# A change to a kernel

A Trainium2 kernel in raw Bass. Each change is traced through the code before it is run; then its result is given, and at the end why.

## The inputs

From the reference program:

~~~python
D_MODEL = 1024
BATCH = 1
SEQ = 256
DEPTH = 2
HEAD_DIM = 64
ATTN_SCALE = HEAD_DIM ** -0.5
ROPE_THETA = 10000.0
Q_BLOCK = 128
NEG_INF = -1e30
NORM_EPS = 1e-6
A_HEADS = D_MODEL // (4 * HEAD_DIM)
A_KV_HEADS = max(1, A_HEADS // 2)
A_WINDOW = 128
B_HEADS = D_MODEL // (4 * HEAD_DIM)
B_KV_HEADS = 1
CMP_STRIDE = 16
CMP_LEN = 2 * CMP_STRIDE
CMP_HIDDEN = 4 * HEAD_DIM
SLC_LEN = 64
SLC_TOPK = 16
NSA_WINDOW = 512
SLC_FORCED_SCORE = 1e9
C_HEAD_DIM = 128
C_HEADS = D_MODEL // (2 * C_HEAD_DIM)
CONV_WIDTH = 4
GDN_CHUNK = 64
D_FF_RAW = -(-8 * D_MODEL // 3)
D_FF = -(-D_FF_RAW // 256) * 256
A_Q = A_HEADS * HEAD_DIM
A_KV = A_KV_HEADS * HEAD_DIM
B_Q = B_HEADS * HEAD_DIM
B_KV = B_KV_HEADS * HEAD_DIM
B_GATES = 3 * B_HEADS
C_QK = C_HEADS * C_HEAD_DIM
MIX_WIDTH = A_Q + B_Q + C_QK
IN_SPLITS = (A_Q, A_KV, A_KV, B_Q, B_KV, B_KV, B_KV, B_KV, B_KV, B_KV, B_GATES, 3 * C_QK, C_QK, C_HEADS, C_HEADS)
IN_WIDTH = sum(IN_SPLITS)
N_HEADS = 16
A_HEADS_2 = 8
def setup_inputs(seed=0):
    out = dict(first_inputs(seed))
    for name, value in second_inputs(seed + 1).items():
        if name != "x":
            out[name + "_2"] = value
    return out
def setup_inputs(seed=0):
    import zlib
    import numpy as np
    out = dict(_drawn_inputs(seed))
    spreads = {}
    factors = {'attn_sinks': 5.828,
     'cmp_pe_k': 8.0,
     'cmp_pe_v': 3.861,
     'idx_k_norm_2': 3.211,
     'ffn_norm_2': 2.752,
     'conv_b_2': 2.769,
     'final_norm_2': 2.835}
    for name, (base, spread) in spreads.items():
        noise = np.random.default_rng([zlib.crc32(name.encode()), seed]).standard_normal(out[name].shape)
        drawn = base * np.exp(spread * noise) if base else spread * noise
        out[name] = jnp.asarray(drawn.astype(out[name].dtype))
    for name, factor in factors.items():
        out[name] = (out[name] * factor).astype(out[name].dtype)
    return out
~~~

## The kernel

This version passes the check below. Parts that the changes do not touch are left out, as marked.

~~~python
import concourse.bass as bass
from concourse import mybir
from contextlib import ExitStack
F32 = mybir.dt.float32
F32R = mybir.dt.float32r
ALU = mybir.AluOpType
ACT = mybir.ActivationFunctionType
AX = mybir.AxisListType
P = 128
S = 256
QT = S // P
D = 1024
KT = D // P
HD = 64
NG = 4
L1 = 2
DFF = 2816
FT = DFF // P
CH = 512
HALF = KT * CH // 2
AHEAD = 3
ADA_L = 6 * D // CH
ADA = L1 * ADA_L
ADA_FIRST = 2 * D // CH
SLOTS = 3
EPS = 1e-6
SCALE = HD ** -0.5
# ... lines 28 to 33 stand in the diff
NORM_AHEAD = 3
DEPTH = 3
# ... lines 36 to 51 left out
class Chain:
    def __init__(self, eng, sem):
        self.eng, self.sem, self.n = eng, sem, 0
    def mark(self, ins):
        self.n += 1
        ins.then_inc(self.sem, 1)
# ... lines 58 to 62 left out
def hybrid_then_mixture(nc, xT, c, vec1, vec2, consts, dist, table, ada, w_mix, w_tok, w_cmp, w_out, w_gu, w_dn,
                        even_in, even_tail, odd_in, w_o2, w_up2, w_dn2, y, bias_dram,
                        bias_wide):
    phases = {}
    halves = []
# ... lines 68 to 74 stand in the diff
                                 at=[], kinds=kinds, tile_event=[])
        for j, kind in enumerate(kinds):
            ends, tiles = KINDS[kind]
            e, n = count["event"], count["chunk"]
# ... lines 79 to 85 stand in the diff
            count["chunk"] += 1
        if kinds[0] == "down":
            u = ph["u0"]
            halves[u:u + 4] = [halves[u], halves[u + 2], halves[u + 1], halves[u + 3]]
        count["tile"] = ph["t0"] + len(ph["tile_event"])
        ph["u1"] = len(halves)
    def ada_chunks(n):
        for _ in range(n):
# ... lines 94 to 101 left out
    UP, DOWN, OUT = ["columns"] * 11, ["down"] * 8, ["columns"] * 2
    ada_chunks(ADA_FIRST)
# ... lines 104 to 110 stand in the diff
        phase(f"gu{l}", UP)
        phase(f"dn{l}", DOWN, FT * P // 2)
    phase("first", ["columns"])
    phase("tail", ["tail"], KT * TAILW)
    phase("even", ["columns", "columns", "tokens", "columns", "columns", "tokens", "columns"])
    phase("o0", OUT)
# ... lines 117 to 141 left out
    with ctx:
        def sb(name, shape):
            return ctx.enter_context(nc.sbuf_tensor(name, shape, F32))
        def sem(name):
            return ctx.enter_context(nc.semaphore(name))
        first_byte = (nc.sbuf_base + 31) // 32 * 32
        ring = sb("ring", [P, SLOTS, KT * CH])
# ... lines 149 to 166 left out
        small = sb("small", [P, 176])
# ... lines 168 to 182 left out
        w_lo = split_part("w_lo", "ring", 0, SLOTS, KT * CH)
# ... lines 184 to 186 left out
        w_hi = split_part("w_hi", "arena", 6656, AHEAD, HALF)
# ... lines 188 to 193 left out
        def view(at, *shape):
            size = 1
# ... lines 196 to 204 left out
        conv = view(3108, 12, S)
# ... lines 206 to 208 left out
        qn = view(3072, NCH, GD)
# ... lines 210 to 223 left out
        tok = pT[:, :, :, :].rearrange("p a t n -> p a (t n)").rearrange("p a (c n) -> p a c n", c=NCH)
# ... lines 225 to 234 left out
        raw = view(21056, 8, S)
# ... lines 236 to 238 left out
        xpe = view(16384, 2, CMP_PAIRS * 32).rearrange("p a (k n) -> p a k n", k=CMP_PAIRS)
# ... lines 240 to 256 left out
        bank = ctx.enter_context(nc.psum_tensor("bank", [P, 8, 512], F32))
# ... lines 258 to 267 left out
        def const(name):
            at, n = CN[name]
# ... lines 270 to 275 stand in the diff
            return ap.rearrange("p (m a) -> p m a", a=1).to_broadcast([ap.shape[0], ap.shape[1], n])
        first_in = sem("first_in")
# ... lines 278 to 285 left out
        gemm_ready = sem("gemm_ready")
        gemm_freed = sem("gemm_freed")
# ... lines 288 to 318 left out
        rot_ready = sem("rot_ready")
        rope_done = sem("rope_done")
# ... lines 321 to 326 stand in the diff
        kc_ps_ready = sem("kc_ps_ready")
        kc_ready = sem("kc_ready")
# ... lines 329 to 339 left out
        gt_ready = sem("gt_ready")
        gt_copied = sem("gt_copied")
# ... lines 342 to 379 left out
        dve_chain = sem("dve_chain")
# ... lines 381 to 391 left out
        LO, HI = slice(0, HD), slice(HD, P)
# ... lines 393 to 395 left out
        def hybrid_units(l):
            us = []
            for qt in range(QT):
                qs, w = slice(qt * P, qt * P + P), P * (qt + 1)
                rows = [(0, LO), (1, LO), (0, HI), (1, HI)]
# ... lines 401 to 430 left out
        def biased_units(q0, k0, v0, groups, bset, g0, sel, step=2):
            us = []
            for g in range(groups):
                for qt in range(QT):
                    qs, w = slice(qt * P, qt * P + P), P * (qt + 1)
                    rows = [(0, LO), (1, LO), (0, HI), (1, HI)]
# ... lines 437 to 463 left out
        def _(sp):
            sp.dma_start(c_in[:, :], c).then_inc(c_loaded, 16)
            def load(n, src, size):
                if n >= SLOTS:
                    kind, value = chunk_end[n - SLOTS]
                    sp.wait_ge(gemm_ready if kind == "event" else acc_ready, value)
                sp.dma_start(ring[:, n % SLOTS, 0:size], src).then_inc(slot_in[n % SLOTS], 16)
            def load_phase(name, src, per_chunk, size):
# ... lines 472 to 476 left out
                if turns > 1:
                    with sp.Fori(0, turns) as i:
                        for j in range(SLOTS):
                            sp.wait_ge(gemm_ready, i * (SLOTS * per_chunk) + e0 + per_chunk * (j + 1))
# ... lines 481 to 488 left out
            full = KT * CH
            def load_ada(m):
                load(ada_at[m], ada[m], full)
            for l in range(L1):
# ... lines 493 to 503 left out
                for j, at in enumerate(phases[f"conv{l}"]["at"]):
                    if l == j == 0:
                        kind, value = chunk_end[at - SLOTS]
                        sp.wait_ge(acc_ready, value)
                        sp.dma_start(ring[:, at % SLOTS, 0:HALF], w_mix[0][0][:, 0:HALF]).then_inc(half_in_first, 16)
# ... lines 509 to 511 left out
                    load(at, w_mix[l][j], full)
                    if l == 0 and j == 1:
                        for dst, src in ((cn[:, CN_FIRST:CNW], consts[:, CN_FIRST:CNW]),
                                         (v1[:, :, V1_FIRST:V1W], vec1[:, :, V1_FIRST:V1W])):
# ... lines 516 to 522 stand in the diff
                load_phase(f"out{l}", w_out[l], 0, full)
                if l == 0:
# ... lines 525 to 534 left out
            sp.wait_ge(gemm_freed, phases["first"]["t0"])
# ... lines 536 to 550 left out
        def _(pe):
            def chunk_in(n):
                pe.wait_ge(slot_in[n % SLOTS], 16 * (n // SLOTS + 1))
            def tile_free(name, j):
                t0 = phases[name]["t0"]
                if name.startswith(("tok", "in")):
                    pe.wait_ge(gemm_freed, t0 + j - 3)
                elif j >= 4:
                    pe.wait_ge(gemm_freed, t0 + j - 3)
# ... lines 560 to 568 stand in the diff
            def three(out, w_parts, x_parts, start, stop):
                (wh, wl), (xh, xl) = w_parts, x_parts
# ... lines 571 to 579 left out
            def normalised(first):
                def wait(k):
                    pe.wait_ge(h_ready, first + k + 1)
                return wait
            def first_tiles(w, src, ready):
                (wh, wl), (xh, xl) = w, src
                for k in range(KT):
# ... lines 587 to 589 left out
                    for m in range(2):
# ... lines 591 to 593 left out
                        if k == KT - 1:
                            last.then_inc(gemm_ready, 1)
            def token_tile(out, w, lo, hi, src, qt, k0=0, ks=KT):
                (wh, wl), (xh, xl) = w, src
                qs = slice(qt * P, qt * P + P)
                for k in range(ks):
# ... lines 600 to 618 stand in the diff
                        if u == 1 and m == 0:
                            channel_tile(out, w, m * P, src, 0, KT // 2)
                            half_in(u)
                            rest = [part_w[:, KT // 2:KT, :] for part_w in w]
# ... lines 623 to 629 stand in the diff
                    w = split_half(u, CH // 2)
                    for qt in range(QT):
                        if part == 0:
                            tile_free(name, j + qt)
                        last = token_tile(bank[:, (first_bank + j + qt) % 4, CH // 2 * part:CH // 2 * (part + 1)], w, 0, CH // 2,
# ... lines 635 to 640 stand in the diff
                        if 0 < k < KT - 2:
                            continue
# ... lines 643 to 654 left out
            def ada_dots(m):
                chunk_in(ada_at[m])
                w = ring[:, ada_at[m] % SLOTS, :].rearrange("p (k n) -> p k n", k=KT)
                for k in range(KT):
                    rows = slice(32 * (k % 4), 32 * (k % 4) + 32)
# ... lines 660 to 662 left out
            def half_dots(m, half):
# ... lines 664 to 669 left out
                for k in range(KT):
                    rows = slice(32 * (k % 4), 32 * (k % 4) + 32)
# ... lines 672 to 686 left out
            def scores(u):
# ... lines 688 to 690 left out
                else:
                    first = stages["hybrid0"][0] if u < stages["hybrid0"][1] else stages["hybrid1"][0]
# ... lines 693 to 697 left out
                    last = nc.tensor.matmul(bank[:, U["bank"] + s // 2, (s % 2) * S:(s % 2) * S + U["w"]],
                                            U["q"][s], U["k"][s], start=True, stop=True)
# ... lines 700 to 725 left out
            def group(l, j, srcs):
                if 2 <= j < 6:
                    pe.wait_ge(gt_copied, 13 * l + j - 1)
                elif 10 <= j < 13:
                    pe.wait_ge(gt_copied, 13 * l + j - 3)
# ... lines 731 to 733 left out
            def token_major(l, part):
                pe.wait_ge(silu_ready, 3 * l + part + 1)
                for cc in range(2):
                    group(l, 2 * part + cc, [conv[:, 4 * part + hd, cc * P:cc * P + P] for hd in range(GH)])
            def rotate(l, t):
                pe.wait_ge(gemm_freed, phases[f"in{l}"]["t0"] + t + 1)
                if t < 2:
                    pe.wait_ge(gt_copied, 13 * l + 6)
                else:
                    pe.wait_ge(rope_done, 7 * l + t - 1)
                nc.tensor.matmul(bank[:, 4 + t % 2, 0:S], const("rot"), raw[:, t, :], start=True, stop=True)\
                    .then_inc(rot_ready, 1)
# ... lines 746 to 753 left out
            def input_columns(l, ready):
# ... lines 755 to 764 left out
                for part in range(2):
                    u = phases[f"tok{l}"]["u0"] + part
                    half_in(u)
                    for qt in range(QT):
                        last = token_tile(bank[:, qt, 0:TOKW], split_half(u, TOKW), 0, TOKW, src, qt,
                                          KT // 2 * part, KT // 2)
                        if part == 1 or qt == QT - 1:
# ... lines 772 to 790 stand in the diff
                pe.wait_ge(xpe_ready, 2 * (l + 1))
                for kv in range(2):
                    nn = phases[f"cmp{l}"]["n0"] + kv
                    chunk_in(nn)
                    w = ring[:, nn % SLOTS, :].rearrange("p (k n) -> p k n", k=CMP_PAIRS)
                    for k in range(CMP_PAIRS):
                        rows = slice(32 * (k % 4), 32 * (k % 4) + 32)
                        last = nc.tensor.matmul(bank[rows, 6, S * kv:S * kv + S], xpe[:, kv, k, :], w[:, k, :],
                                                start=k < 4, stop=k >= CMP_PAIRS - 4, tile_position=(0, 32 * (k % 4)))
                    last.then_inc(gemm_ready, 1)
                pe.wait_ge(rope_done, 7 * (l + 1))
                scores(u0)
                pe.wait_ge(gemm_freed, phases[f"out{l}"]["t0"])
# ... lines 804 to 814 left out
                pe.wait_ge(gt_copied, 13 * (l + 1))
# ... lines 816 to 953 left out
            def up(name, n, m_next=None):
                ph = phases[name]
                u0, t0 = ph["u0"], ph["t0"]
# ... lines 957 to 1113 left out
            def even_layer(first):
                t0, h0 = phases["first"]["t0"], phases["first"]["u0"]
# ... lines 1116 to 1129 left out
                nc.tensor.matmul(bank[:, 6, 0:S], const("halves"), tmp[:, 0, :], start=True, stop=True)\
# ... lines 1131 to 1280 left out
        def _(act):
            ch = Chain(act, act_chain)
            def norm_squares(n, scale=None, shift=None):
# ... lines 1284 to 1288 left out
                for j in range(4):
                    if ph:
# ... lines 1291 to 1294 left out
                        if j == 3 and n in added:
                            nc.scalar.activation(std[:, 0:1], const("eps"), ACT.Sqrt)
                            for k in (KT - 2, KT - 1):
                                act.wait_ge(gemm_freed, ph["t0"] + k + 1)
                                nc.scalar.activation(h[:, k, :], x[:, k, :], ACT.Square).then_inc(sq_ready, 1)
                            continue
                        act.wait_ge(gemm_freed, ph["t0"] + 2 * j + 2)
                    nc.scalar.activation(h[:, 2 * j:2 * j + 2, :], x[:, 2 * j:2 * j + 2, :], ACT.Square)\
                        .then_inc(sq_ready, 1)
                    if scale is not None:
                        if j == 0 and shift is not None:
                            nc.scalar.activation(unscaled[:, :, S], shift, ACT.Copy).then_inc(unscaled_ready, 1)
# ... lines 1307 to 1316 left out
            def norm_high(n, shift=None):
                for k in range(KT):
# ... lines 1319 to 1321 left out
                    if shift is None:
                        ins = nc.scalar.activation(hi_T[:, k, :], h[:, k, :], ACT.Copy)
                    else:
                        ins = nc.scalar.activation(hi_T[:, k, :], h[:, k, :], ACT.Identity, bias=shift[:, k:k + 1])
                    ins.then_inc(h_hi_ready, 1)
# ... lines 1327 to 1340 stand in the diff
                if u == 0:
                    act.wait_ge(half_in_first, 16)
                else:
                    act.wait_ge(slot_in[slot], 16 * (halves[u][0] // SLOTS + 1))
                at = piece * HALF // 2
                nc.scalar.activation(w_hi[:, u, at:at + HALF // 2], ring[:, slot, u * HALF + at:u * HALF + at + HALF // 2], ACT.Copy)\
# ... lines 1347 to 1350 left out
            def ada_rows(m):
# ... lines 1352 to 1354 left out
                nc.scalar.activation(acc[:, m % 2, :], bank[:, ada_bank(m), :], ACT.Copy).then_inc(acc_ready, 1)
# ... lines 1356 to 1361 left out
            def take(name, j, dst, src, func=ACT.Copy):
                act.wait_ge(gemm_ready, phases[name]["tile_event"][j])
                nc.scalar.activation(dst, src, func).then_inc(gemm_freed, 1)
# ... lines 1365 to 1380 left out
            def take_conv(l, t):
                act.wait_ge(gemm_ready, phases[f"conv{l}"]["tile_event"][t])
                nc.scalar.activation(conv_in[:, t, 3:3 + S], bank[:, t % 4, 0:S], ACT.Copy)
                nc.scalar.activation(conv[:, t, :], bank[:, t % 4, 0:S], ACT.Copy,
                                     scale=vec(l, "conv")[:, 36 + t:37 + t]).then_inc(gemm_freed, 1)
            def four(ap):
                return ap.rearrange("p (a n) -> p a n", a=4)
            def rows_of(l, part):
                for cc in range(2):
                    j, b = 2 * part + cc, 4 + cc
                    act.wait_ge(gt_ready, 15 * l + j + 1)
                    if part < 2:
                        for i in range(GH):
                            at = 128 + NCH * part + GH * cc + i
                            ch.mark(nc.scalar.activation(sq_tok[:, GH * cc + i, :], bank[:, b, i * P:i * P + P], ACT.Square,
                                                         accum_out=small[:, at:at + 1]))
                        nc.scalar.activation(tok[:, part, GH * cc:GH * cc + GH, :], four(bank[:, b, :]), ACT.Copy)\
                            .then_inc(gt_copied, 1)
                    else:
                        for i in range(GH):
                            at = 160 + GH * cc + i
                            last = nc.scalar.activation(vb[:, GH * cc + i, :], bank[:, b, i * P:i * P + P], ACT.Copy,
                                                        scale=small[:, at:at + 1])
                        last.then_inc(gt_copied, 1)
            def input_columns(l):
                u0, name = phases[f"conv{l}"]["u0"], f"in{l}"
                def conv_half(i):
                    take_conv(l, 2 * i)
# ... lines 1409 to 1416 stand in the diff
                conv_silu(l, 0)
                conv_half(4)
                rows_of(l, 0)
# ... lines 1420 to 1424 left out
                act.wait_ge(gemm_freed, phases[f"in{l}"]["t0"])
                for qt in range(QT):
                    nc.scalar.activation(small[:, 16 * qt:16 * qt + 12], tokp[:, qt, GATES:GATES + 12], ACT.Exp, scale=-1.0)
                    last = nc.scalar.activation(small[:, 16 * qt + 12:16 * qt + 16], tokp[:, qt, B_COL:B_COL + 4],
                                                ACT.Exp, scale=-1.0)
                last.then_inc(gate_exp, 1)
                rows_of(l, 1)
                conv_silu(l, 2)
# ... lines 1433 to 1441 stand in the diff
                nc.scalar.activation(small[:, 128:144], small[:, 128:144], ACT.Sqrt, bias=const("eps")).then_inc(g_fun, 1)
# ... lines 1443 to 1445 left out
                nc.scalar.activation(Dm, Dm, ACT.Exp)
# ... lines 1447 to 1453 stand in the diff
                def group(j, dst):
                    act.wait_ge(gt_ready, 15 * l + j + 1)
                    nc.scalar.activation(dst, four(bank[:, (j - 6) % 4, :]), ACT.Copy).then_inc(gt_copied, 1)
                act.wait_ge(gemm_ready, phases[f"cmp{l}"]["e0"] + 2)
                nc.scalar.activation(cmp_part, bank[:, 6, :], ACT.Copy).then_inc(cmp_rows, 1)
# ... lines 1459 to 1472 left out
                nc.scalar.activation(vc[:, :], bank[0:N_CMP, 6, 64:64 + HD], ACT.Copy).then_inc(kc_ready, 1)
                for lv in range(LEVELS):
# ... lines 1475 to 1478 left out
                    if lv == LEVELS - 1:
                        act.wait_ge(t1_ready, (l + 1) * 2 * LEVELS)
                        nc.scalar.activation(T1[HI], of_chunks(bank[HI, 0, :]), ACT.Copy).then_inc(t1_copied, 2)
# ... lines 1482 to 1492 left out
                nc.scalar.activation(wT, four(bank[:, 2, :]), ACT.Copy).then_inc(u_copied, 1)
                late_high(l, 1, 2)
                act.wait_ge(state_ready, l + 1)
                nc.scalar.activation(st, four(bank[:, 3, :]), ACT.Copy).then_inc(state_copied, 1)
                for cc in range(2):
# ... lines 1498 to 1506 left out
                    nc.scalar.activation(small[:, at], small[:, 144 + GH * cc:148 + GH * cc], ACT.Sqrt,
                                         bias=const("eps"), scale=1.0 / GD).then_inc(o_std, 1)
                    if cc == 0:
                        act.wait_ge(o_evac, evacs_before(stages[f"hybrid{l}"][1]))
                        nc.scalar.activation(hi_T[:, 0:4, :], mix[:, 0:4, :], ACT.Copy).then_inc(mix_hi_ready, 1)
# ... lines 1512 to 1614 left out
                    act.wait_ge(gemm_ready, phases[name]["tile_event"][j + qt])
# ... lines 1616 to 1627 left out
            def even_layer():
                h0, u0 = phases["first"]["u0"], stages["even"][0]
                def columns(j, i, ts):
# ... lines 1631 to 1687 left out
            def odd_layer():
                h0, u0 = phases["odd"]["u0"], stages["odd"][0]
                def columns(j, i, t):
# ... lines 1691 to 1772 left out
        def _(dve):
# ... lines 1774 to 1785 left out
            def normalise(n, scale, shift=None):
# ... lines 1787 to 1795 left out
                for k in range(KT):
# ... lines 1797 to 1799 left out
                    if shift is None:
                        ins = V.tensor_tensor(h_lo[:, k, :], h[:, k, :], hi_T[:, k, :].bitcast(F32), ALU.subtract)
                    else:
                        ins = V.scalar_tensor_tensor(out=h_lo[:, k, :], in0=h[:, k, :], scalar=shift[:, k:k + 1],
# ... lines 1804 to 1807 left out
                if norm_input[n] and not before:
                    low(phases[norm_input[n]]["u1"] - 1 + AHEAD)
# ... lines 1810 to 1817 stand in the diff
            def scale_tiles(name):
                ph = phases[name]
                dve.wait_ge(gemm_ready, ph["e0"] + 4)
# ... lines 1821 to 1825 left out
            def first_low(u, piece):
                slot, at = halves[u][0] % SLOTS, piece * HALF // 2
# ... lines 1828 to 1881 left out
                    .then_inc(o_evac, 1)
            ga = small[:, 64:64 + NCH]
# ... lines 1884 to 1890 stand in the diff
                dve.wait_ge(gate_exp, l + 1)
                ch(V.tensor_scalar(small[:, 0:32], small[:, 0:32], 1.0, None, ALU.add))
                ch(V.reciprocal(small[:, 0:32], small[:, 0:32]))
                ch(V.tensor_copy(beta.rearrange("p (c h) -> p c h", c=QT),
                                 small[:, 0:32].rearrange("p (c n) -> p c n", c=QT)[:, :, 12:16]))
# ... lines 1896 to 1898 left out
                V.tensor_copy(ga, small[:, 80:88]).then_inc(g_arg, 1)
            def log_decays(l):
# ... lines 1901 to 1904 left out
                                          op0=ALU.mult, op1=ALU.mult))
                V.tensor_copy(gB, along(g, P)).then_inc(g_ready, 1)
# ... lines 1907 to 1915 stand in the diff
                dve.wait_ge(gc_ready, l + 1)
                ch(V.tensor_copy(gc, bank[:, 7, 0:NCH]))
                for i in range(NCH):
                    ch.mark(V.tensor_scalar(Dm[:, i, :], bank[:, 4 + i // 4, (i % 4) * P:(i % 4) * P + P],
                                            gc[:, i:i + 1], 0.0, ALU.subtract, ALU.min))
                for cc in range(2):
# ... lines 1922 to 1925 left out
                    ch.mark(last)
                ch.wait()
                V.tensor_copy(ekd, ekd).then_inc(g_arg, 1)
            def decayed(l):
                dve.wait_ge(g_fun, 4 * l + 4)
# ... lines 1931 to 1936 stand in the diff
                dve.wait_ge(gemm_freed, phases[f"in{l}"]["t0"] + t + 1)
                dve.wait_ge(rot_ready, 6 * l + t + 1)
                ch.mark(V.tensor_tensor(tmp[:, 0, :], raw[:, t, :], const("cos"), ALU.mult))
                ch(V.tensor_tensor(tmp[:, 1, :], bank[:, 4 + t % 2, 0:S], const("sin"), ALU.mult))
# ... lines 1941 to 1951 stand in the diff
                                along(vec(l, pe_name)[rows, 8 * hf:8 * hf + 8], N_CMP), ALU.add)
                    last.then_inc(xpe_ready, 1)
            def convolution(l, part):
                cw = vec(l, "conv").rearrange("p (j t) -> p j t", j=4)
                dve.wait_ge(gemm_freed, phases[f"conv{l}"]["t0"] + 4 * part + 4)
                for tap in range(3):
                    if tap:
                        ch.wait()
                    for t in range(4 * part, 4 * part + 4):
                        ins = V.scalar_tensor_tensor(out=conv[:, t, :], in0=conv_in[:, t, tap:tap + S],
# ... lines 1962 to 1967 left out
            def input_columns(l):
# ... lines 1969 to 1989 left out
                log_decays(l)
# ... lines 1991 to 2002 stand in the diff
                V.tensor_copy(rot[HI, 6, :], rot[LO, 5, :]).then_inc(rope_done, 1)
                decayed(l)
            def mixing(l):
# ... lines 2006 to 2018 left out
                for lv in range(LEVELS):
                    here, there = (0, 2) if lv % 2 == 0 else (2, 0)
                    done = l * 2 * (LEVELS - 1) + 2 * (lv - 1)
                    if lv == 0:
                        dve.wait_ge(mb_ready, l * LEVELS + 1)
                        for d, (rows, cs) in enumerate(BLOCKS):
                            dve.wait_ge(t1_ready, l * 2 * LEVELS + d + 1)
                            ins = V.tensor_tensor(X[rows, :, cs], over(ident[rows, cs], NCH), of_chunks(bank[rows, here + d, :]),
                                                  ALU.subtract)
                        ins.then_inc(x_upd, 1)
                        for half in range(2):
                            hs = slice(4 * half, 4 * half + 4)
                            ins = V.tensor_tensor(XT[:, hs], over(ident, 4), MbT[:, 0, hs], ALU.subtract)
                        ins.then_inc(x_upd, 1)
                    elif lv < LEVELS - 1:
                        dve.wait_ge(dx_ready, done + 1)
                        for d, (rows, cs) in enumerate(BLOCKS):
                            ins = V.tensor_tensor(X[rows, :, cs], X[rows, :, cs], of_chunks(bank[rows, there + d, :]), ALU.subtract)
                        ins.then_inc(x_upd, 1)
                        dve.wait_ge(dx_ready, done + 2)
                        for d, (rows, cs) in enumerate(BLOCKS):
                            ins = V.tensor_tensor(XT[rows, :, cs], XT[rows, :, cs], of_chunks(bank[rows, here + d, :]), ALU.subtract)
# ... lines 2041 to 2089 left out
                dve.wait_ge(gemm_freed, phases[name]["t0"] + tiles)
# ... lines 2091 to 2122 left out
            def residual(name, gate, late=None):
# ... lines 2124 to 2128 left out
                for k in range(KT):
# ... lines 2130 to 2134 left out
                    dve.wait_ge(gemm_ready, ph["tile_event"][k])
                    at = 4 + k % 3 if each == 2 else OUT_BANKS[k] if name in ("o0", "o1") else \
                        MIXED_BANKS[k] if name.startswith("out") else k % 4
                    for part in range(each):
                        ps = bank[:, at, part * S:(part + 1) * S]
                        if gate is None:
                            ins = V.tensor_tensor(x[:, k, :], x[:, k, :], ps, ALU.add)
                        else:
                            ins = V.scalar_tensor_tensor(out=x[:, k, :], in0=ps, scalar=gate[:, k:k + 1], in1=x[:, k, :],
# ... lines 2144 to 2176 left out
            def modulation(l, m0, m1, read=None):
                at = MOD_COL + 4 * ADA_L * l
                ins = V.tensor_tensor(mod[:, l, 4 * m0:4 * m1], bank[:, 7, at + 4 * m0:at + 4 * m1],
# ... lines 2180 to 2194 left out
            for l in range(L1):
# ... lines 2196 to 2214 left out
                def gate_chunk(j, turn=None):
                    step = 0 if turn is None else turn * (4 * SLOTS)
                    tiles = 0 if turn is None else turn * (2 * SLOTS)
                    first = turn is None and j == 0
# ... lines 2219 to 2253 left out
            def index_sums(i):
                g, qt, w = i // QT, i % QT, P * (i % QT + 1)
                dve.wait_ge(ix_relu, i + 1)
                for s in range(NG):
# ... lines 2258 to 2261 left out
                    else:
                        ins = V.scalar_tensor_tensor(out=score[:, qt, 0:w], in0=src, scalar=col,
# ... lines 2264 to 2392 left out
            for l, woven_layer in enumerate((even_layer, odd_layer)):
# ... lines 2394 to 2399 left out
                def value_chunk(j, turn=None):
                    step = 0 if turn is None else turn * (4 * SLOTS)
                    tiles = 0 if turn is None else turn * (2 * SLOTS)
                    first = turn is None and j == 0
# ... lines 2404 to 2424 left out
                    for b in range(2):
                        dve.wait_ge(sg_ready, tiles + FT * (L1 + l) + 2 * j + b + 1)
                        dve.wait_ge(gemm_freed, step + ph["t0"] + 4 * j + 2 * b + 2)
# ... lines 2428 to 2443 left out
        def _(pool):
            ch = Chain(pool, pool_chain)
            G = nc.gpsimd
            def probabilities(u):
# ... lines 2448 to 2450 left out
                ins = G.tensor_tensor(out, out, along(rec[:, b, :], w), ALU.mult)
                if U.get("valid") is not None:
                    ch(ins)
                    ins = G.tensor_tensor(out, out, U["valid"], ALU.mult)
# ... lines 2455 to 2482 left out
            pool.wait_ge(c_ready, 1)
# ... lines 2484 to 2490 stand in the diff
                for lv in range(LEVELS):
                    probabilities(u0 + lv)
                    if lv + 1 < LEVELS:
# ... lines 2494 to 2498 left out
                        G.tensor_tensor(MbT[:, (lv + 1) % 2], MT, over(lm, NCH), ALU.mult).then_inc(mb_ready, 1)
# ... lines 2500 to 2509 left out
def shape_constants():
# ... lines 2511 to 2513 left out
    parts = {}
    inv = (f(1) / (f(10000.0) ** (np.arange(0, HD, 2, dtype=f) / f(HD)))).astype(f)
    ang = (np.arange(S, dtype=f)[:, None] * inv[None, :]).astype(f)
    parts["cos"] = np.tile(np.cos(ang).T, (4, 1))
    parts["sin"] = np.tile(np.sin(ang).T, (4, 1))
# ... lines 2519 to 2530 left out
    end = np.arange(N_CMP)[None, :] * 16 + 31
# ... lines 2532 to 2548 left out
def kernel(**inputs):
# ... lines 2550 to 2554 left out
    def cols(v):
        return v.reshape(-1, P).T
    def pack(w):
        return w.reshape(w.shape[0] // P, P, w.shape[1]).transpose(1, 0, 2).reshape(P, -1)
    def halved(w):
        return np.stack([np.concatenate([pack(w[:, c:c + CH // 2]), pack(w[:, c + CH // 2:c + CH])], axis=1)
                         for c in range(0, w.shape[1], CH)])
    def chunks(w, width):
        return np.stack([pack(w[:, c:c + width]) for c in range(0, w.shape[1], width)])
    def pairs(w):
        lo, hi = w[:, :DFF].reshape(-1, FT, P), w[:, DFF:].reshape(-1, FT, P)
        return np.stack([lo, hi], axis=2).reshape(w.shape[0], 2 * DFF)
    def wide(v):
        return np.broadcast_to(v[None, :], (P, v.size))
    w_mix, w_tok, vec1 = [], [], []
    for l in range(L1):
# ... lines 2571 to 2579 stand in the diff
        vec1.append(np.concatenate([
            cols(a["norm_mix"][l]), cols(a["norm_ffn"][l]), cols(a["ada_b"][l]),
# ... lines 2582 to 2591 left out
    parts, dist = shape_constants()
    knorm = a["idx_k_norm_2"][0]
    parts.update(final1=cols(a["final_norm"]), final2=cols(a["final_norm_2"]),
                 knorm=np.concatenate([knorm, knorm])[:, None])
# ... lines 2596 to 2630 left out
~~~

## The check

Each version is built for the chip and then run in the instruction-level simulator with its race detector on. The run must end, and the outputs must be finite and agree with the reference within bounds. A version can fail by a data race, a semaphore race, a deadlock, NaN or inf, wrong values, a read of memory that it has not written, or a refusal by the build. The simulator fills memory that was never written with NaN and refuses most reads of bytes that still belong to an earlier tile. The race detector takes semaphore waits and drains, with what follows from them, as order. Queue order serves between TensorE's matmuls and transposes, except in the row-tile case below; on another engine it does not order a compute instruction's write after an earlier compute instruction's read, whatever the distance. It also counts as data races, when nothing orders them, two engines on one PSUM bank and 32-partition quadrant, reads included; two matmuls from different row tiles of one tiling mode into one bank and quadrant; and two Pool instructions in which different Q7 cores both read or both write the same 16 partitions, the cores being counted from each operand's start partition. A wait on an engine's compute instruction covers its earlier compute instructions. Most reads of SBUF or PSUM bytes last written under another tensor's name are refused, padding included.

## Change 1, to the kernel above

~~~diff
--- before.py
+++ after.py
@@ -28,6 +28,7 @@
 NEG = -1e30
 N_CMP = S // 16 - 1
 CMP_PAIRS = 16
+CMP_AT = 3 * P
 GH = 4
 GD = 128
 NCH = QT * GH
@@ -68,7 +69,7 @@
     count = dict(chunk=0, event=0, tile=0)
     chunk_end = []
     ada_at = []
-    KINDS = dict(columns=((2, 4), (1, 2, 3, 4)), tokens=((1, 3), (2, 3)), rows=((1, 3), (2, 3)),
+    KINDS = dict(columns=((2, 4), (1, 2, 3, 4)), three=((2, 3), (1, 2, 3)), tokens=((1, 3), (2, 3)), rows=((1, 3), (2, 3)),
                  down=((1, 2), (2,)), tail=((1,), (1,)), compress=((), ()))
     def phase(name, kinds, size=HALF):
         ph = phases[name] = dict(n0=count["chunk"], e0=count["event"], t0=count["tile"], u0=len(halves), chunks=len(kinds),
@@ -79,7 +80,8 @@
             ph["at"].append(n)
             if kind == "down" and j < 2:
                 ends, tiles = ((1, 3), (3,)) if j == 0 else ((0, 2), (2,))
-            halves.extend((n, part, size, e + end) for part, end in enumerate(ends))
+            halves.extend((n, part * size, size // 2 if kind == "three" and part else size, e + end)
+                          for part, end in enumerate(ends))
             ph["tile_event"].extend(e + t for t in tiles)
             chunk_end.append(("event", e + ends[-1] if ends else e + 1))
             count["event"] += (2 if kind == "down" else ends[-1]) if ends else 1
@@ -104,7 +106,7 @@
     for l in range(L1):
         phase(f"conv{l}", ["columns"] * 3)
         phase(f"tok{l}", ["rows"], KT * TOKW // 2)
-        phase(f"in{l}", ["columns"] * 2 + ["tokens"])
+        phase(f"in{l}", ["columns", "three", "tokens"])
         phase(f"cmp{l}", ["compress"] * 2)
         ada_chunks(6)
         phase(f"out{l}", OUT)
@@ -270,6 +272,7 @@
             return cn[:, at:at + n]
         ident = const("ident")
         upper = const("upper")
+        rqk = small[:, 128:144]
         def over(ap, n):
             return ap.rearrange("p (a m) -> p a m", a=1).to_broadcast([ap.shape[0], n, ap.shape[1]])
         def along(ap, n):
@@ -321,6 +324,9 @@
         conv_ready = sem("conv_ready")
         silu_ready = sem("silu_ready")
         xpe_ready = sem("xpe_ready")
+        xpe_zeroed = sem("xpe_zeroed")
+        rows_known = sem("rows_known")
+        qn_ready = sem("qn_ready")
         cmp_rows = sem("cmp_rows")
         cmp_sums = sem("cmp_sums")
         hid_ready = sem("hid_ready")
@@ -516,7 +522,8 @@
                             sp.dma_start(dst, src).then_inc(consts_in, 16)
                 load(phases[f"tok{l}"]["n0"], w_tok[l], KT * TOKW)
                 for j, at in enumerate(phases[f"in{l}"]["at"]):
-                    load(at, w_mix[l][3 + j], full)
+                    size = KT * CMP_AT if j == 1 else full
+                    load(at, w_mix[l][3 + j][:, 0:size], size)
                 load_phase(f"cmp{l}", w_cmp[l], 0, full)
                 for j in range(6):
                     load_ada(m + j)
@@ -560,9 +567,9 @@
                 elif j == 0 and t0:
                     pe.wait_ge(gemm_freed, t0)
             def split_half(u, cols):
-                n, part, size, _ = halves[u]
+                n, at, size, _ = halves[u]
                 hi = w_hi[:, u % AHEAD, 0:size].rearrange("p (k n) -> p k n", n=cols)
-                lo = w_lo[:, n % SLOTS, part * size:(part + 1) * size].rearrange("p (k n) -> p k n", n=cols)
+                lo = w_lo[:, n % SLOTS, at:at + size].rearrange("p (k n) -> p k n", n=cols)
                 return hi, lo
             def half_in(u):
                 pe.wait_ge(w_lo_ready, u + 1)
@@ -600,19 +607,20 @@
                     last = three(out, (xh[:, k0 + k, qs], xl[:, k0 + k, qs]), (wh[:, k, lo:hi], wl[:, k, lo:hi]),
                                  k0 + k == 0, k0 + k == KT - 1)
                 return last
-            def columns_chunk(name, nn, j, src, ready=None, first_bank=0, parts=(0, 1)):
+            def columns_chunk(name, nn, j, src, ready=None, first_bank=0, parts=(0, 1), between=None):
                 for part in parts:
                     u = phases[name]["u0"] + 2 * nn + part
                     if u < 2:
                         pe.wait_ge(first_lo_ready[u], 1)
                     else:
                         half_in(u)
-                    w = split_half(u, CH // 2)
+                    cols = halves[u][2] // KT
+                    w = split_half(u, cols)
                     if ready and j + part == 0:
                         tile_free(name, 0)
                         first_tiles(w, src, ready)
                         continue
-                    for m in range(2):
+                    for m in range(cols // P):
                         t = j + 2 * part + m
                         tile_free(name, t)
                         out = bank[:, (first_bank + t) % 4, 0:S]
@@ -623,7 +631,9 @@
                             channel_tile(out, rest, m * P, src, KT // 2, KT // 2).then_inc(gemm_ready, 1)
                             continue
                         channel_tile(out, w, m * P, src).then_inc(gemm_ready, 1)
-            def tokens_chunk(name, nn, j, first_bank=0, parts=(0, 1)):
+                        if between and m == 0:
+                            between()
+            def tokens_chunk(name, nn, j, first_bank=0, parts=(0, 1), between=None):
                 for part in parts:
                     u = phases[name]["u0"] + 2 * nn + part
                     half_in(u)
@@ -635,6 +645,8 @@
                                           (hi_T, h_lo), qt)
                         if part == 1 or qt == QT - 1:
                             last.then_inc(gemm_ready, 1)
+                        if between and qt == 0:
+                            between()
             def norm_sums(n):
                 for k in range(KT):
                     if n in added:
@@ -772,19 +784,19 @@
                             last.then_inc(gemm_ready, 1)
                 token_major(l, 1)
                 columns_chunk(name, 0, 0, src, first_bank=2, parts=(0,))
-                token_major(l, 2)
-                columns_chunk(name, 0, 0, src, first_bank=2, parts=(1,))
+                columns_chunk(name, 0, 0, src, first_bank=2, parts=(1,), between=lambda: token_major(l, 2))
                 rotate(l, 0)
                 rotate(l, 1)
                 columns_chunk(name, 1, 4, src, first_bank=2, parts=(0,))
                 rotate(l, 2)
                 rotate(l, 3)
                 columns_chunk(name, 1, 4, src, first_bank=2, parts=(1,))
-                rotate(l, 4)
-                rotate(l, 5)
-                tokens_chunk(name, 2, 8, 2, parts=(0,))
+                def last_rotations():
+                    rotate(l, 4)
+                    rotate(l, 5)
+                tokens_chunk(name, 2, 7, 2, parts=(0,), between=last_rotations)
                 log_decays(l)
-                tokens_chunk(name, 2, 8, 2, parts=(1,))
+                tokens_chunk(name, 2, 7, 2, parts=(1,))
             def mixing(l):
                 m = ADA_L * l + ADA_FIRST
                 u0 = stages[f"hybrid{l}"][0]
@@ -1327,14 +1339,14 @@
             def high(u, turn=None, late_now=False):
                 if u >= len(halves) or u in unsplit or (u in late and not late_now):
                     return
-                n, part, size, _ = halves[u]
+                n, at, size, _ = halves[u]
                 slot, arrived = n % SLOTS, 16 * (n // SLOTS + 1)
-                if part == 0:
+                if at == 0:
                     act.wait_ge(slot_in[slot], arrived if turn is None else turn * 16 + arrived)
                 if u >= AHEAD:
                     used = halves[u - AHEAD * (2 if u - AHEAD in unsplit else 1)][3]
                     act.wait_ge(gemm_ready, used if turn is None else turn * (4 * SLOTS) + used)
-                nc.scalar.activation(w_hi[:, u % AHEAD, 0:size], ring[:, slot, part * size:(part + 1) * size], ACT.Copy)\
+                nc.scalar.activation(w_hi[:, u % AHEAD, 0:size], ring[:, slot, at:at + size], ACT.Copy)\
                     .then_inc(w_hi_ready, 3 if u + 1 in unsplit else 1)
             def first_high(u, piece):
                 slot = halves[u][0] % SLOTS
@@ -1409,8 +1421,13 @@
                     take_conv(l, 2 * i + 1)
                     high(u0 + i + AHEAD)
                 def raw_half(i):
-                    for t in (2 * i, 2 * i + 1):
+                    for t in (2 * i, 2 * i + 1) if i < 3 else ():
                         take(name, t, raw[:, t, :], bank[:, (t + 2) % 4, 0:S])
+                    if i == 3:
+                        act.wait_ge(gemm_ready, phases[name]["tile_event"][6])
+                        nc.scalar.activation(raw[:, 6, :], bank[:, 0, 0:S], ACT.Copy)
+                        nc.scalar.activation(raw[LO, 7, :], bank[HI, 0, 0:S], ACT.Copy)
+                        nc.scalar.activation(raw[HI, 7, :], bank[LO, 0, 0:S], ACT.Copy).then_inc(gemm_freed, 1)
                     high(u0 + 8 + i + AHEAD)
                 for i in range(4):
                     conv_half(i)
@@ -1433,9 +1450,9 @@
                 high(u0 + 7 + AHEAD)
                 raw_half(0)
                 act.wait_ge(g_arg, 3 * l + 1)
+                rows_of(l, 2)
                 nc.scalar.activation(small[:, 64:64 + NCH], small[:, 64:64 + NCH], ACT.Exp)
                 nc.scalar.activation(small[:, 88:92], vec(l, "a_log"), ACT.Exp).then_inc(g_fun, 1)
-                rows_of(l, 2)
                 act.wait_ge(g_arg, 3 * l + 2)
                 nc.scalar.activation(small[:, 64:64 + NCH], small[:, 64:64 + NCH], ACT.Ln).then_inc(g_fun, 1)
                 ch.wait()
@@ -1447,7 +1464,7 @@
                 nc.scalar.activation(small[:, 112:112 + NCH], small[:, 104:104 + NCH], ACT.Exp)
                 nc.scalar.activation(small[:, 120:120 + NCH], small[:, 120:120 + NCH], ACT.Exp).then_inc(g_fun, 1)
                 for qt in range(QT):
-                    take(name, 8 + qt, z[:, qt, :], bank[:, 2 + qt, :], ACT.Silu)
+                    take(name, 7 + qt, z[:, qt, :], bank[:, 1 + qt, :], ACT.Silu)
             def mixing(l):
                 m = ADA_L * l + ADA_FIRST
                 u0 = stages[f"hybrid{l}"][0]
@@ -1810,8 +1827,8 @@
             def low(u, turn=None, late_now=False):
                 if u >= len(halves) or u in unsplit or (u in late and not late_now):
                     return
-                n, part, size, _ = halves[u]
-                at = slice(part * size, (part + 1) * size)
+                n, at, size, _ = halves[u]
+                at = slice(at, at + size)
                 dve.wait_ge(w_hi_ready, u + 1 if turn is None else turn * (2 * SLOTS) + u + 1)
                 V.tensor_tensor(w_lo[:, n % SLOTS, at], ring[:, n % SLOTS, at], w_hi[:, u % AHEAD, 0:size].bitcast(F32),
                                 ALU.subtract).then_inc(w_lo_ready, 3 if u + 1 in unsplit else 1)
@@ -1884,7 +1901,6 @@
             relu = small[:, 72:72 + NCH]
             ea, g, gc = small[:, 88:92], small[:, 96:96 + NCH], small[:, 104:104 + NCH]
             eg, ekd = small[:, 112:112 + NCH], small[:, 120:120 + NCH]
-            rqk = small[:, 128:144]
             beta = small[:, 160:160 + NCH]
             ga3 = ga.rearrange("p (c h) -> p c h", c=QT)
             def gates(l):
@@ -1907,9 +1923,8 @@
             def unit_rows(l):
                 dve.wait_ge(g_fun, 4 * l + 3)
                 ch(V.reciprocal(rqk, rqk))
-                ch(V.tensor_scalar(rqk[:, 0:NCH], rqk[:, 0:NCH], GD ** -0.5, None, ALU.mult))
+                V.tensor_scalar(rqk[:, 0:NCH], rqk[:, 0:NCH], GD ** -0.5, None, ALU.mult).then_inc(rows_known, 1)
                 dve.wait_ge(gt_copied, 13 * l + 6)
-                ch.mark(V.tensor_tensor(qn, tok[:, 0], along(rqk[:, 0:NCH], GD), ALU.mult))
                 ch(V.tensor_tensor(kn, tok[:, 1], along(rqk[:, NCH:2 * NCH], GD), ALU.mult))
                 ch.mark(V.tensor_tensor(kb, kn, along(beta, GD), ALU.mult))
             def decays(l):
@@ -1931,6 +1946,7 @@
                 ch.mark(V.tensor_tensor(Dm, Dm, over(upper, NCH), ALU.mult))
                 ch.mark(V.tensor_tensor(kbg, kb[:, GH:NCH], along(eg[:, GH:NCH], GD), ALU.mult))
                 ch(V.tensor_tensor(kd, kn[:, 0:GH], along(ekd[:, 0:GH], GD), ALU.mult))
+                dve.wait_ge(qn_ready, l + 1)
                 V.tensor_tensor(qd, qn[:, GH:NCH], along(eg[:, GH:NCH], GD), ALU.mult).then_inc(scaled, 1)
                 dve.wait_ge(scaled, l + 1)
             def rope(l, t):
@@ -1941,11 +1957,11 @@
                 V.tensor_tensor(rot[:, t, :], tmp[:, 0, :], tmp[:, 1, :], ALU.add).then_inc(rope_done, 1)
                 dve.wait_ge(rope_done, 7 * l + t + 1)
             def blocks(l):
-                ch(V.memset(xpe[:, :, :, :], 0.0))
-                dve.wait_ge(gemm_freed, phases[f"in{l}"]["t0"] + 8)
+                dve.wait_ge(xpe_zeroed, l + 1)
+                dve.wait_ge(gemm_freed, phases[f"in{l}"]["t0"] + 7)
                 for kv, pe_name in enumerate(("pe_k", "pe_v")):
                     for two, rows in enumerate((LO, HI)):
-                        base = raw[rows, 6 + kv, :].rearrange("p (n q a) -> p a q n", q=8, a=2)[:, two]
+                        base = raw[rows, 6 + (kv ^ two), :].rearrange("p (n q a) -> p a q n", q=8, a=2)[:, two]
                         for hf in range(2):
                             last = V.tensor_tensor(
                                 xpe[rows, kv, 8 * hf:8 * hf + 8, 0:N_CMP], base[:, :, hf:hf + N_CMP],
@@ -1991,12 +2007,12 @@
                 rope(l, 0)
                 rope(l, 1)
                 lows(12, 13)
-                unit_rows(l)
                 rope(l, 2)
                 rope(l, 3)
                 lows(13, 14)
                 rope(l, 4)
                 rope(l, 5)
+                unit_rows(l)
                 blocks(l)
                 decays(l)
                 V.tensor_copy(rot[LO, 6, :], rot[HI, 5, :])
@@ -2484,7 +2500,14 @@
             for l in range(L1):
                 if l == 0:
                     pool.wait_ge(consts_in, 16 * 2)
-                pool.wait_ge(gemm_freed, phases[f"in{l}"]["t0"] + 10)
+                pool.wait_ge(gemm_freed, phases[f"conv{l}"]["t0"] + 4)
+                G.memset(xpe[:, :, :, :], 0.0).then_inc(xpe_zeroed, 1)
+                pool.wait_ge(xpe_zeroed, l + 1)
+                pool.wait_ge(rows_known, l + 1)
+                pool.wait_ge(gt_copied, 13 * l + 6)
+                G.tensor_tensor(qn, tok[:, 0], along(rqk[:, 0:NCH], GD), ALU.mult).then_inc(qn_ready, 1)
+                pool.wait_ge(qn_ready, l + 1)
+                pool.wait_ge(gemm_freed, phases[f"in{l}"]["t0"] + 9)
                 z4 = z.rearrange("p c (h n) -> p (c h) n", h=GH)
                 G.tensor_tensor(z4, z4, over(vec(l, "gnorm"), NCH), ALU.mult).then_inc(z_scaled, 1)
                 u0 = stages[f"hybrid{l}"][0]
@@ -2571,9 +2594,9 @@
         w = a["w_in"][l]
         aq, bq = w[:, 0:256].reshape(D, 4, HD), w[:, 512:768]
         first = np.concatenate([aq[:, 0], aq[:, 2], aq[:, 1], aq[:, 3], w[:, 256:384], bq, w[:, 896:960], w[:, 1024:1088],
-                                w[:, 768:832], w[:, 768:832], w[:, 832:896], w[:, 832:896]], axis=1)
-        first = np.concatenate([w[:, 1164:2700], first, w[:, 2700:3212]], axis=1)
-        w_mix.append(halved(first))
+                                w[:, 768:896]], axis=1)
+        three = np.concatenate([pack(first[:, CH:CH + CH // 2]), pack(first[:, CH + CH // 2:]), np.zeros((P, KT * P), np.float32)], axis=1)
+        w_mix.append(np.concatenate([halved(w[:, 1164:2700]), halved(first[:, 0:CH]), three[None], halved(w[:, 2700:3212])]))
         gates = w[:, 1152:1164].reshape(D, 3, 4)[:, :, slots].reshape(D, 12)
         w_tok.append(pack(np.concatenate([w[:, 384:512], w[:, 960:1024], w[:, 1088:1152], gates, w[:, 3212:3220]], axis=1)))
         w2k = a["cmp_k_w2"][l]
~~~

### Trace

1. Hunks in order.
- `CMP_AT = 384`; kind `three` (ends 2,3; three tiles); `halves` now stores a column offset; phase `in` becomes columns, three, tokens.
- `rqk` hoisted; semaphores `xpe_zeroed`, `rows_known`, `qn_ready` added.
- SP loads 3072 columns for chunk 1 of `in`.
- `split_half`, `high`, `low` use the offset; `columns_chunk` takes its width from the half; `between` callbacks added.
- PE moves `token_major(l, 2)` and rotations 4 and 5; tokens start at tile 7.
- ACT fills `raw[6]` and `raw[7]` from bank 0, frees once, moves `rows_of(l, 2)`, and reads z from banks 1 and 2.
- DVE drops the qn product and the xpe memset, moves `unit_rows`, reads `raw` with `kv ^ two`. Pool takes both dropped operations.
- The host builds the narrow chunk.

2. Do the weights fit? Columns of `first`: 256+128+256+64+64+128 = 896, seven tiles. The third matrix is 8·256 + 8·128 + 1024 zeros = 4096 wide, so the concatenation gives 3+1+1+1 = 6 chunks, each 128 by 4096. SP loads 8·384 = 3072 of chunk 4. Part 0 covers 0:2048 at width 256; part 1 has `at = 1*2048`, size 1024, `cols = 128`, so 2048:3072. The ring, `w_hi` and `w_lo` accesses use the same range, and nothing past 3072 is read.

3. Counts for `in`. Tile events: chunk 0 gives +1 to +4, `three` gives +5, +6, +7, tokens +9, +10. PE increments: four, then two, then one (`range(cols // P)` runs once, t = 4+2 = 6), then one and two for tokens. These match ends 4, 7 and 8/10. `gemm_freed`: ACT takes 0..5 (six), one for tile 6, two for z, nine in all. `len(tile_event)` is 4+3+2 = 9. DVE's `t0 + 7` and Pool's `t0 + 9` agree. Halves per phase stay at two per chunk, so `u % AHEAD` is unmoved.

4. Banks with `first_bank=2`: tiles 0..6 use 2,3,0,1,2,3,0; z uses (2+7)%4 = 1 and 2. `tile_free` waits `t0 + j - 3`: tile 6 needs t0+3, which is tile 2 freed from bank 0; tile 7 needs t0+4, tile 3 freed from bank 1; tile 8 needs t0+5, tile 4 freed from bank 2. ACT reads `1 + qt`, the same banks. The counts close this.

5. Does the swap give the right operands? Tile 6 holds k in LO and v in HI. `raw[LO,7]` gets HI (v), `raw[HI,7]` gets LO (k). With kv=0: LO reads raw 6 (k), HI reads raw 7 (k). With kv=1: LO reads raw 7 (v), HI reads raw 6 (v). The last copy increments `gemm_freed`, and a wait on it covers the two before it. ACT may read PSUM, and each operand starts at partition 0 or 64.

6. Can the moved work deadlock? ACT: `raw_half(0)`, wait `g_arg`, `rows_of(l, 2)`, then `g_fun`. `rows_of` needs `token_major(l, 2)`, which follows tile 2, hence half u0+9. DVE's `lows(12, 13)` follows `log_decays(l)` and the first ropes, and the numbering puts the lows below 12 ahead of `log_decays`, in lines left out. ACT's `high(u0+9)` and, inside `raw_half(0)`, `high(u0+11)` come before the `g_arg` wait. Tile 2 waits `t0 - 1`, freed earlier, and groups 4 and 5 wait `gt_copied` 13l+3 and 13l+4, from `rows_of(l, 1)`. No cycle appears.

7. Rotations 4 and 5 now sit after the first token tile. That tile needs half u0+12: `lows(12, 13)` runs after rope 1 and needs only rotations 0 and 1, already issued. Rotation 4 waits `rope_done` 7l+3 (rope 2) and rotation 5 7l+4 (rope 3); DVE reaches `lows(13, 14)` only after rope 3, and its high half needs u0+10 consumed, already done. `log_decays` on PE still comes after both rotations.

8. `unit_rows` waits `g_fun` 4l+3 and `gt_copied` 13l+6, neither produced from DVE work behind it. `reciprocal` goes through `ch`, so kn's second half of `rqk` is ordered. The scaled half goes to Pool by `rows_known`. kb's mark is no longer waited on in `blocks`; `ch(V.tensor_copy(gc, ...))` in `decays` waits the chain before kbg or kd reads kb or kn.

9. Pool's qn at 3072:4096 overlaps conv (3108 on) and perhaps the end of conv_in. PE readers of conv are finished once `gt_copied` reaches 13l+6: ACT copied what those matmuls produced. DVE's convolution accesses precede its `rows_known` increment, and a wait on an engine's compute instruction covers its earlier compute instructions. Both operands are in SBUF, legal for GpSimd. The Trainium skill's page "GPSIMD Engine Reference" warns that consecutive Pool instructions are no barrier between cores; explicit waits on `xpe_zeroed` and `qn_ready` follow the two.

10. Who reads qn? DVE waits `qn_ready` before qd, and `scaled` follows. Does PE read qn for its transposes under `rope_done` 7(l+1) alone? That increment precedes `decayed`, so it would no longer cover Pool's write. Group lines 804 to 814 are left out, and where PE waits on `scaled` is not printed. qd itself needs `scaled`, and a wait at the head of the groups would cover qn. This stays open, without a printed fault.

11. The early xpe memset, 16384:17408, runs after conv tile 4 is freed. conv_in, conv and w_hi (6656:12800) and raw (21056:23104) are clear of it. Several other views (sq_tok, unscaled) are not printed. For l=1 the conv tiles depend on the normalisation after the whole earlier layer, so old readers are finished. `blocks` waits `xpe_zeroed` l+1 before it writes.

12. Do first scores hit a z bank still unread? `scores(u0)` precedes the wait on `out` t0, which equals in t0+9. The chunked mixing occupies banks 0 to 3 and cmp bank 6, which points the units at 4 and 5, whose DVE readers in `decays` precede `rope_done` 7. The unit's bank value is not printed.

13. Weighing: every printed count, bank and half closes. The riskiest new access is Pool's qn write; `pool.wait_ge(gt_copied, 13 * l + 6)` with `rows_known` closes its front and `dve.wait_ge(qn_ready, l + 1)` before `scaled` its back. The remaining danger would be a data race on qn or on xpe's unseen neighbours. A pass is the likelier result.

Verdict before the run: it passes the check (chance of passing: 72 in 100).

### Result

The version passed the check. It also gave the right result on a Trainium2 chip.

## Why change 1 passed

A near version failed with a data race:

~~~text
RaceCondition: Single-core race (core 0)
READ(small) without proper synchronization with prior op WRITE(small) which is DVE instruction #71, but this READ is only synchronized with DVE instructions through #68.
Prior Instruction I-14251 : DVE TensorCopy wait:S[dve_chain]>=37 out=[dt.float32@small_set+160:[[176, 128], [1, 8]]] in=[dt.float32@small_set+12:[[176, 128], [16, 2], [1, 4]]]  update:S[dve_chain]++1
Current Instruction I-11637 : ACT Activation wait:S[gt_ready]>=5 out=[dt.float32@arena_set+2048:[[23104, 128], [1, 128]]] in=[dt.float32@bank_set+2048:[[4096, 128], [1, 128]], 0, dt.float32@small_set+160:[[176, 128], [1, 1]], 0] func=ActivationFunctionType.Copy 
~~~

From that version to this one:

~~~diff
--- before.py
+++ after.py
@@ -1450,6 +1450,6 @@
                 high(u0 + 7 + AHEAD)
                 raw_half(0)
+                act.wait_ge(g_arg, 3 * l + 1)
                 rows_of(l, 2)
-                act.wait_ge(g_arg, 3 * l + 1)
                 nc.scalar.activation(small[:, 64:64 + NCH], small[:, 64:64 + NCH], ACT.Exp)
                 nc.scalar.activation(small[:, 88:92], vec(l, "a_log"), ACT.Exp).then_inc(g_fun, 1)
~~~

The easiest place to break was the moved `rows_of(l, 2)`. For part 2 it copies with `scale=small[:, at:at + 1]`, `at = 160 + GH * cc + i`, so its scale operand is `beta = small[:, 160:160 + NCH]`. DVE writes those columns in `gates`, with `ch(V.tensor_copy(beta...` from `small` columns 12 to 15 of each block of 16, and only later runs `V.tensor_copy(ga, small[:, 80:88]).then_inc(g_arg, 1)`.

The copy's own wait, on `gt_ready`, covers the PE result and not DVE's write. Here `act.wait_ge(g_arg, 3 * l + 1)` stands before `rows_of(l, 2)`. By the checker's stated rule a wait on an engine's compute instruction covers its earlier compute instructions, so the `beta` write is ordered. The two exponentials come after.

The near version had the same lines with the wait after `rows_of(l, 2)`. Its message fits exactly: the writer is a DVE TensorCopy into `small_set+160`, instruction #71. The reader is the ACT activation waiting `gt_ready` >= 5 (15·0 + 4 + 1, the first copy of part 2), which scales by column 160. ACT was ordered with DVE only through #68. In the kernel before the change the same `g_arg` wait already preceded `rows_of(l, 2)`, with the exponentials between them.

The trace in hindsight. The forecast was right, but the decisive access was not examined. Step 6 wrote down the correct order, "wait `g_arg`, `rows_of(l, 2)`, then `g_fun`", yet tested it only for deadlock; it never asked who writes the scale columns 160 to 167. Step 13 put the chief risk elsewhere, on the Pool product, and so left the `beta` read unclosed. Recounted steps: the counts that the forecast rests on hold. Step 2 is wrong in one detail: only the ring and `w_lo` use `at:at + size`, while `w_hi` is indexed `0:size` in its own slot by ACT, DVE and PE alike, so nothing breaks. Step 11's "conv tile 4" is loose: `t0 + 4` means four tiles freed, the last being tile 3 in the numbering of steps 3 and 4. Step 10 (the transposes), step 11 (the neighbouring views) and step 12 (the unit's bank, inferred from where the mixing works) rested on left-out lines or a guess; the pass settles those doubts for the simulator. The chip run gave right values, which does not by itself show any order.

To carry over. When a block is moved on one engine across a wait, list every operand it reads, per-partition `scale` columns included, and check that the wait covering each operand's writer still comes before it.
